# A change to a kernel

A Trainium2 kernel in raw Bass. Each change is traced through the code before it is run; then its result is given, and at the end why.

## The inputs

From the reference program:

~~~python
D_MODEL = 1024
BATCH = 1
SEQ = 256
DEPTH = 1
POOL_WINDOWS = (2, 4, 8, 16)
POOL_GROUPS = 4
POOL_GROUP_DIM = 128
POOL_WIDTH = POOL_GROUPS * POOL_GROUP_DIM
ATTN_HEADS = 8
ATTN_HEAD_DIM = 128
ATTN_WIDTH = ATTN_HEADS * ATTN_HEAD_DIM
KV_DIM = ATTN_HEAD_DIM
IDX_HEADS = 4
IDX_DIM = 64
TOPK_MAX = 256
Q_BLOCK = 128
N_BUCKETS = 32
MAX_DISTANCE = 128
N_MEM = 256
MEM_HEADS = 4
MEM_HEAD_DIM = 128
MEM_WIDTH = MEM_HEADS * MEM_HEAD_DIM
D_FF = -(-8 * D_MODEL // (3 * 256)) * 256
EPS = 1e-6
IN_SPLITS = (POOL_WIDTH, ATTN_WIDTH, KV_DIM, KV_DIM, IDX_HEADS * IDX_DIM, IDX_DIM, IDX_HEADS, D_MODEL, D_MODEL)
IN_WIDTH = sum(IN_SPLITS)
DEPTH_2 = 2
N_A_LAYERS = DEPTH_2 // 2
N_B_LAYERS = DEPTH_2 - N_A_LAYERS
DN_ALPHA = (2.0 * DEPTH_2) ** 0.25
DN_BETA = (8.0 * DEPTH_2) ** -0.25
LN_EPS = 1e-5
FFN_DIM = int(math.ceil(8 * D_MODEL / 3 / 256)) * 256
SGU_HIDDEN = 4 * D_MODEL
SGU_HALF = SGU_HIDDEN // 2
SGU_GROUPS = 8
SGU_GROUP_DIM = SGU_HALF // SGU_GROUPS
def setup_inputs(seed=0):
    out = dict(first_inputs(seed))
    for name, value in second_inputs(seed + 1).items():
        if name != "x":
            out[name + "_2"] = value
    return out
def setup_inputs(seed=0):
    import zlib
    import numpy as np
    out = dict(_drawn_inputs(seed))
    spreads = {}
    factors = {'norm_mix_post': 3.62,
     'pool_scale': 3.472,
     'norm_mem_pre': 4.209,
     'norm_mem_kv': 2.9,
     'norm_mem_post': 4.056,
     'norm_ffn_pre': 3.812,
     'norm_ffn_post': 16.072,
     'rel_table_2': 4.115,
     'sgu_ln_g_2': 8.0,
     'sgu_ln_b_2': 51.23,
     'sgu_b_s_2': 4.786,
     'cmp_b1_2': 24.293}
    for name, (base, spread) in spreads.items():
        noise = np.random.default_rng([zlib.crc32(name.encode()), seed]).standard_normal(out[name].shape)
        drawn = base * np.exp(spread * noise) if base else spread * noise
        out[name] = jnp.asarray(drawn.astype(out[name].dtype))
    for name, factor in factors.items():
        out[name] = (out[name] * factor).astype(out[name].dtype)
    return out
~~~

## The kernel

This version passes the check below. Parts that the changes do not touch are left out, as marked.

~~~python
from contextlib import ExitStack
import numpy as np
import concourse.bass as bass
from concourse import mybir
F32 = mybir.dt.float32
F32R = mybir.dt.float32r
I32 = mybir.dt.int32
ALU = mybir.AluOpType
ACT = mybir.ActivationFunctionType
AX_X = mybir.AxisListType.X
P = 128
D = 1024
S = 256
KD = D // P
DFF = 2816
FC = 256
FSTEPS = DFF // FC
HEADS1, HEADS2 = 8, 16
NCMP = 15
# ... lines 20 to 28 left out
K_ID, K_HOT, K_TRI, K_ICNT, K_BLK, K_CMASK, K_REV, K_END = 0, 128, 640, 896, 960, 964, 996, 1124
# ... lines 30 to 45 left out
    for tb in range(2):
# ... lines 47 to 49 left out
def build(nc, A, out):
    ctx = ExitStack()
    with ctx:
        def sb(name, shape, dt=F32):
            return ctx.enter_context(nc.sbuf_tensor(name, shape, dt))
        def sem(name):
            return ctx.enter_context(nc.semaphore(name))
# ... lines 57 to 61 left out
        st_hi = sb("st_hi", [P, 16, S], F32R)
# ... lines 63 to 65 left out
        silu = sb("silu", [P, 2, FC])
        hidden = sb("hidden", [P, 2, FC])
        res = sb("res", [P, 2, D])
        tmp = sb("tmp", [P, 2, D])
        gb = sb("gb", [P, 2, D])
        con = sb("con", [P, K_END])
        vec = sb("vec", [P, V_END])
        table = sb("table", [P, P])
        sumsq = sb("sumsq", [P, 14])
        stats = sb("stats", [P, 2, 24])
        mv = sb("mv", [P, 2, 2])
# ... lines 77 to 88 stand in the diff
        reverse = con[:, K_REV:K_REV + P]
        def carve(start, *dims):
            n = int(np.prod(dims))
            a = big[:, start:start + n]
            if len(dims) == 2:
                return a.rearrange("p (a b) -> p a b", b=dims[1])
            if len(dims) == 3:
                return a.rearrange("p (a b c) -> p a b c", b=dims[1], c=dims[2])
            if len(dims) == 4:
                return a.rearrange("p (a b c d) -> p a b c d", b=dims[1], c=dims[2], d=dims[3])
            return a
        def view(ap, *dims):
            return bass.AP(ap.tensor, ap.offset, [list(ap.ap[0])] + [list(d) for d in dims])
# ... lines 102 to 131 left out
        bias2 = carve(0, HEADS2, S)
        shifted2 = carve(4096, HEADS2, S)
        q2 = carve(4096, HEADS2 // 2, S)
        k2 = carve(6144, 4, 2, S)
        probT2 = carve(8192, 2, 512)
        v2 = carve(9216, 2, 2, S)
# ... lines 138 to 146 stand in the diff
        cmp_gr = carve(13216, 2, 4, P)
        cmp_w2 = carve(14240, 2, 2, P)
        cmp_x = carve(14752, 2, 256)
        tmpf = tmp[:, :, :].rearrange("p a b -> p (a b)")
        cmp_p = tmpf[:, 0:1024].rearrange("p (x n) -> p x n", n=32)
        cmp_pT = tmpf[:, 1024:2048].rearrange("p (g t) -> p g t", g=4)
# ... lines 153 to 168 left out
        w_used = sem("w_used")
        bank_full = [sem(f"bank_full{b}") for b in range(8)]
        bank_read = [sem(f"bank_read{b}") for b in range(8)]
        hi_rounded = sem("hi_rounded")
# ... lines 173 to 183 left out
        exp_ready = sem("exp_ready")
        prob_ready = sem("prob_ready")
# ... lines 186 to 190 left out
        cmp_f_ready = sem("cmp_f_ready")
        cmp_gr_ready = sem("cmp_gr_ready")
# ... lines 193 to 199 stand in the diff
        pool_step = sem("pool_step")
        out_stored = sem("out_stored")
        unit_loads = []
        unit_len = []
        first = {}
# ... lines 205 to 208 left out
        def unit(w, k0, kt, c0, cols):
# ... lines 210 to 215 left out
        def columns_256(name, w, c0, n):
            first[name] = len(unit_loads)
            for j in range(n):
                unit(w, 0, KD, c0 + 256 * j, 256)
# ... lines 220 to 258 left out
        columns_256("v2", KV, 768, 1)
        columns_256("v2w", KV, 1280, 1)
        for slot in range(2):
            columns_256(("cin", slot), KV, 256 * slot, 1)
            first["cw1", slot] = len(unit_loads)
            for k0 in (0, 8):
                unit(A["cmp_w1_2"][slot], k0, 8, 0, 256)
# ... lines 266 to 274 stand in the diff
        GU = A["w_gate_up"]
        SWIGLU = [(GU[:, 0:DFF], GU[:, DFF:2 * DFF], A["w_down"])]
# ... lines 277 to 286 left out
        def plan(key, bank, split=False, times=1, unit=None):
            use[key] = (bank, fills[bank])
            fills[bank] += times
            if unit is None:
                signal[key] = (bank_full[bank], signals[bank] + 1)
                signals[bank] += times
            else:
                signal[key] = (w_used, unit + 1)
            if split:
                plan_split(key, times)
        def plan_split(key, times=1):
# ... lines 298 to 389 left out
        plan("kc", 5)
        plan(("cg", 1), 0, unit=first["cw1", 1] + 1)
        plan_ffn(3)
        plan("k2", 4, unit=first["k2"])
# ... lines 394 to 414 stand in the diff
        plan_ffn(4)
        def bank(key):
            return ps[:, use[key][0], :]
        def full(key, i=0):
            s, n = signal[key]
            return s, n + i
        def read(key, i=0):
            b, n = use[key]
            return bank_read[b], n + 1 + i
        def is_full(key):
            return bank_full[use[key][0]], 1
        def is_read(key):
            return bank_read[use[key][0]], 1
# ... lines 428 to 452 left out
        ATT0 = {"self": 0, "mem": HEADS1, "nsa": HEADS1 + 4}
        block = ctx.enter_context(nc.Block())
        @block.sync
        def _(sp):
            for tb in range(2):
                sp.dma_start(res[:, tb, :], A["x"][0, tb * P:tb * P + P, :]).then_inc(x_loaded[tb], 16)
            sp.dma_start(ident, A["shape_consts"][:, K_ID:K_ID + P]).then_inc(ident_loaded, 16)
# ... lines 460 to 508 left out
        def _(pe):
            def room(key):
                b, n = use[key]
                if n:
                    pe.wait_ge(bank_read[b], n)
# ... lines 514 to 522 left out
            def features(u, tiles, k0=0, st=None):
                w = weights(u, KD, unit_len[u] // KD)
                for t, (c, o) in enumerate(tiles):
                    for k in range(KD):
                        if st is not None and t == 0 and k % 4 == 0:
                            wait_st(st, k // 4)
                        mm = product(o, [x[:, k, c:c + P] for x in w], [x[:, k0 + k, :] for x in (st_hi, st_lo)],
                                     k == 0, k == KD - 1)
                return mm
# ... lines 532 to 553 left out
            def wait_st(name, q):
                for tb in range(2):
                    pe.wait_ge(*read(("st", name, tb, q)))
# ... lines 557 to 646 left out
            def feature_pairs(name, n, k0=0, st=None):
                for j in range(n):
                    key = (name, j)
                    room(key)
                    features(first[name] + j, [(0, bank(key)[:, 0:S]), (P, bank(key)[:, S:2 * S])],
                             k0, st if j == 0 else None).then_inc(w_used, 1)
# ... lines 653 to 678 left out
            for t in range(HEADS1 + 3):
                h = t
                if h < HEADS1:
# ... lines 682 to 685 left out
                    L = bank(("L1", h))
# ... lines 687 to 690 left out
                if 0 <= h < HEADS1:
                    room(("T1", h))
                    pe.wait_ge(prob_ready, ATT0["self"] + h + 1)
                    T, pr = bank(("T1", h)), prob1[:, h % 3, :]
# ... lines 695 to 698 left out
                if 0 <= h < HEADS1:
                    room(("O1", h))
                    pe.wait_ge(*read(("T1", h)))
                    O, pT = bank(("O1", h)), probT1[:, h % 2, :]
# ... lines 703 to 879 left out
            def cmp_in(slot):
                key = ("cin", slot)
                room(key)
                features(first["cin", slot], [(0, bank(key)[:, 0:S]), (P, bank(key)[:, S:2 * S])]).then_inc(w_used, 1)
            def cmp_hidden(slot):
# ... lines 885 to 889 left out
                for half in range(2):
# ... lines 891 to 894 left out
                    mm.then_inc(w_used, 1)
            def cmp_turn(slot):
# ... lines 897 to 902 left out
                mm.then_inc(*is_full(key))
# ... lines 904 to 917 left out
            mm.then_inc(*is_full("kc"))
            cmp_hidden(1)
            swiglu(3)
            def keys2(name):
                room(name)
                features(first[name], [(0, bank(name)[:, 0:S]), (P, bank(name)[:, S:2 * S])]).then_inc(w_used, 1)
            keys2("k2")
            cmp_turn(1)
# ... lines 926 to 950 stand in the diff
                for f in range(2):
                    mm = pe.matmul(bank("vc")[:, g * 64:g * 64 + 64], cmp_gr[:, f, g, :],
                                   cmp_w2[:, 1, f, 0:64], start=f == 0, stop=f == 1)
            mm.then_inc(*is_full("vc"))
            pe.wait_ge(*read("g2"))
            room("g2T")
            for tb in range(2):
# ... lines 958 to 1031 stand in the diff
            chunked(first["o2"], 2, KD, lambda c, tb: ("y", "nsa", tb, c), tail=True, waits=heads2,
                    ahead=lambda: turn_st("ln4", res, 0, 0))
            swiglu(4, "ln4", res)
        @block.scalar
        def _(act):
            nxt = [0]
            chain = [0]
            def link(ins):
                chain[0] += 1
                ins.then_inc(act_step, 1)
                act.wait_ge(act_step, chain[0])
            def split(u, s, q, n=UNIT):
                act.wait_ge(raw_loaded[s], 32 * (q + 1))
                if not isinstance(u, int) or u >= RING:
                    act.wait_ge(w_used, u - 2)
                act.copy(whi[:, s, 0:n], raw[:, s, 0:n]).then_inc(whi_ready, 1)
            def upto(u):
                while nxt[0] <= min(u, UNITS - 1):
                    n = nxt[0]
                    split(*at(n), unit_len[n])
                    nxt[0] += 1
            def beside(u):
                upto(u + 2)
            def st_out(name, tb, tiles=KD, k0=0):
                for q in range(tiles // 4):
                    key = ("st", name, tb, q)
                    act.wait_ge(*full(key))
                    act.copy(st_hi[:, k0 + 4 * q:k0 + 4 * q + 4, tb * P:tb * P + P],
                             bank(key).rearrange("p (k t) -> p k t", k=4)).then_inc(hi_rounded, 1)
            def square(name, src, tb, junk):
                c = SQ[name, tb]
                act.activation(junk, src, ACT.Square, accum_out=sumsq[:, c:c + 1]).then_inc(sumsq_ready, 1)
# ... lines 1064 to 1132 left out
            for t in range(HEADS1 + 4):
# ... lines 1134 to 1137 left out
                if t < HEADS1:
                    b = t % 3
                    act.wait_ge(max_ready, ATT0["self"] + t + 1)
                    act.activation(prob1[:, b, 0:P], prob1[:, b, 0:P], ACT.Exp, bias=negmax[:, b, 0:1],
                                   accum_out=rowsum[:, b, 0:1])
                    act.activation(prob1[:, b, P:384], prob1[:, b, P:384], ACT.Exp, bias=negmax[:, b, 1:2],
                                   accum_out=rowsum[:, b, 1:2]).then_inc(exp_ready, 1)
# ... lines 1145 to 1315 left out
            def kv_out(name):
                br = int(name[-1] == "w")
                act.wait_ge(*full(name))
                act.copy(v2[:, :, br, :], bank(name).rearrange("p (a b) -> p a b", a=2)).then_inc(*is_read(name))
            def keys_out(name):
                br = int(name[-1] == "w")
                act.wait_ge(*full(name))
                for x in range(2):
                    for y in range(2):
                        mm = act.copy(k2[64 * x:64 * x + 64, y::2, br, :],
                                      bank(name)[64 * y:64 * y + 64, :].rearrange("p (a b) -> p a b", a=2))
                        if (x, y) != (1, 1):
                            link(mm)
                mm.then_inc(*is_read(name))
# ... lines 1330 to 1342 left out
            def cmp_round(slot):
                act.wait_ge(cmp_f_ready, 2 * slot + 1)
                fh = st_hi[:, 8:12, :].rearrange("p a b -> p (a b)")[:, 0:960]
                act.copy(fh, cmp_f[:, :, :].rearrange("p a b -> p (a b)")).then_inc(hi_rounded, 1)
            def cmp_hidden(slot):
                key = ("cg", slot)
                act.wait_ge(*full(key))
                act.copy(cmp_x[0:60, slot, :], bank(key)[0:60, 0:256]).then_inc(*is_read(key))
# ... lines 1351 to 1372 left out
            for j in range(4, 8):
                bias_out(("rev2", j), bias2[:, 2 * j:2 * j + 2, :])
            act.wait_ge(*full("kc"))
            act.copy(kc[:, :, :].rearrange("p a b -> p (a b)"), bank("kc")[:, 0:P]).then_inc(*is_read("kc"))
            beside(first["cw1", 1])
            beside(first["cw1", 1] + 1)
            cmp_hidden(1)
# ... lines 1380 to 1436 stand in the diff
            swiglu(4, "ln4")
        @block.vector
        def _(dve):
            nxt = [0]
            chain = [0]
            def link(ins):
                chain[0] += 1
                ins.then_inc(dve_step, 1)
                dve.wait_ge(dve_step, chain[0])
            def split(u, s, q, n=UNIT):
# ... lines 1447 to 1449 left out
                dve.tensor_tensor(wlo[:, s, 0:n], raw[:, s, 0:n], whi[:, s, 0:n].bitcast(F32),
                                  ALU.subtract).then_inc(wlo_ready, 1)
            def upto(u):
                while nxt[0] <= min(u, UNITS - 1):
                    n = nxt[0]
                    if n not in BY_POOL:
                        split(*at(n), unit_len[n])
                    nxt[0] += 1
            def beside(u):
                upto(u + 2)
            def st_out(name, tb, tiles=KD, k0=0, part=None):
                for q in range(tiles // 4):
# ... lines 1462 to 1464 left out
                    dve.wait_ge(hi_rounded, split_no[key] + 1)
                    hi, lo = (x[:, k0 + 4 * q:k0 + 4 * q + 4, tb * P:tb * P + P] for x in (st_hi, st_lo))
                    dve.tensor_tensor(lo, bank(key).rearrange("p (k t) -> p k t", k=4), hi.bitcast(F32),
                                      ALU.subtract).then_inc(*is_read(key))
# ... lines 1469 to 1474 left out
            def pre_norm(name, src, dst, tb):
                dve.wait_ge(gb_loaded[1], GB1[name])
                y = root(name, tb)
                for (h, a), (_, o) in zip(halves(src, tb), halves(dst, tb)):
                    dve.scalar_tensor_tensor(o, a, y, gb[:, 1, 512 * h:512 * h + 512], ALU.mult,
                                             ALU.mult).then_inc(xn_ready, 1)
            def post_norm_rms(n, name, tb):
                dve.wait_ge(gb_loaded[0], GB0[n])
                y = root(name, tb)
                for h, t in halves(tmp, tb):
                    key = ("y", n, tb, h)
                    dve.scalar_tensor_tensor(t, bank(key), y, gb[:, 0, 512 * h:512 * h + 512], ALU.mult,
                                             ALU.mult).then_inc(*is_read(key))
# ... lines 1488 to 1612 left out
            for t in range(HEADS1 + 4):
                if t < HEADS1:
                    b = t % 3
                    dve.wait_ge(*full(("L1", t)))
                    L = bank(("L1", t))
# ... lines 1618 to 1709 left out
            def swiglu(n):
# ... lines 1711 to 1716 left out
                def hidden_last(tb):
                    key = ("hid_last", n, tb)
                    dve.wait_ge(hi_rounded, split_no[key] + 1)
                    hi, lo = (x[:, 8:10, tb * P:tb * P + P] for x in (st_hi, st_lo))
# ... lines 1721 to 1782 left out
            def um_low(n):
                j = SGU_ORDER[n]
                dve.wait_ge(um_rounded, n + 1)
                hi, lo = (x[:, 2 * j:2 * j + 2, :] for x in (st_hi, st_lo))
# ... lines 1787 to 1823 left out
            def cmp_in(slot):
# ... lines 1825 to 1827 left out
                dve.tensor_tensor(view(cmp_f[:, 0, 0:1], (60, 16), (15, 4), (1, 15)),
                                  view(e[:, 0, 0:1], (1, 16), (P, 4), (8, 15)),
                                  view(pe_vec, (1, 16), (0, 4), (0, 15)), ALU.add).then_inc(cmp_f_ready, 1)
                fh, fl = (x[:, 8:12, :].rearrange("p a b -> p (a b)")[:, 0:960] for x in (st_hi, st_lo))
                dve.wait_ge(hi_rounded, split_no["cf", slot] + 1)
                dve.tensor_tensor(fl, cmp_f[:, :, :].rearrange("p a b -> p (a b)"), fh.bitcast(F32),
                                  ALU.subtract).then_inc(cmp_f_ready, 1)
# ... lines 1835 to 1846 left out
            beside(first["k2"])
            st_out("ln3", 0, k0=8)
            st_out("ln3", 1, k0=8)
            beside(first["k2w"])
            for j in range(4, 8):
                dve.wait_ge(*read(("rev2", j)))
# ... lines 1853 to 1920 stand in the diff
            for tb in range(2):
                sum_out("nsa", tb, 0, False)
            upto(first["ffn", 4])
            post_norm_ln("nsa", "ln4", False, early=True)
# ... lines 1925 to 1927 left out
        def _(pool):
            chain = [0]
            def link(ins):
                chain[0] += 1
                ins.then_inc(pool_step, 1)
                pool.wait_ge(pool_step, chain[0])
# ... lines 1934 to 1945 left out
            def split(u):
# ... lines 1947 to 1950 left out
                pool.tensor_tensor(wlo[:, s, 0:n], raw[:, s, 0:n], whi[:, s, 0:n].bitcast(F32),
                                   ALU.subtract).then_inc(wlo_ready, 1)
# ... lines 1953 to 1963 left out
            pool.dma_start(table[0:32, HEADS1:HEADS1 + HEADS2], A["rel_table_2"]).then_inc(table_loaded, 16)
# ... lines 1965 to 2044 left out
            pool.dma_start(shifted2[:, :, :], bass.AP(bias_rows, HEADS1 * 512,
                                                      [[1, P], [512, HEADS2], [1, S]])).then_inc(bias2_loaded, 16)
# ... lines 2047 to 2052 left out
            pool.memset(cmp_g[:, :, :, :], 0.0).then_inc(zeros_ready, 1)
            layer_norm(("ffn", 2), first["v2"])
            load_norm(3)
# ... lines 2056 to 2081 stand in the diff
            load_norm(5)
            for tb in range(2):
                var_root(("ffn", 4), tb)
_MATRICES = ["x", "mem", "norm_mix_pre", "norm_mem_kv", "norm_mem_pre", "norm_ffn_pre", "norm_mix_post", "w_in", "pool_w", "w_proj_pool", "w_proj_attn", "rel_bias_table",
             "w_out", "norm_mem_post", "w_q_mem", "w_kv_mem", "w_o_mem", "norm_ffn_post", "w_gate_up", "w_down",
             "rel_table_2", "ln_g_2", "ln_b_2", "ffn_w1_2", "ffn_w3_2", "ffn_w2_2", "sgu_w_in_2", "sgu_ln_g_2",
             "sgu_ln_b_2", "sgu_w_s_2", "sgu_w_out_2", "kv_w_2", "cmp_w1_2", "cmp_w2_2", "nsa_w_qg_2", "nsa_w_o_2"]
def _columns(v):
    return np.ascontiguousarray(np.asarray(v).reshape(-1, P).T)
def kernel(**inputs):
# ... lines 2092 to 2095 left out
    parts = [_columns(inputs["pool_scale"])]
# ... lines 2097 to 2101 left out
    A = {name: nc.dram_tensor(f"in_{name}", a.shape, mybir.dt.from_np(a.dtype), kind="ExternalInput").ap()
         for name, a in arrays.items()}
# ... lines 2104 to 2107 left out
~~~

## The check

Each version is built for the chip and then run in the instruction-level simulator with its race detector on. The run must end, and the outputs must be finite and agree with the reference within bounds. A version can fail by a data race, a semaphore race, a deadlock, NaN or inf, wrong values, a read of memory that it has not written, or a refusal by the build. The simulator fills memory that was never written with NaN and refuses most reads of bytes that still belong to an earlier tile.

## Change 1, to the kernel above

~~~diff
--- before.py
+++ after.py
@@ -77,12 +77,12 @@
         meansq = sb("meansq", [P, 48])
         rstd = sb("rstd", [P, 48])
         top8 = sb("top8", [P, 8])
-        rowmax = sb("rowmax", [P, 4, 4])
+        rowmax = sb("rowmax", [P, 6, 4])
         negmax = sb("negmax", [P, 3, 4])
-        rowsum = sb("rowsum", [P, 4, 4])
-        factor = sb("factor", [P, 4, 4])
+        rowsum = sb("rowsum", [P, 6, 4])
+        factor = sb("factor", [P, 6, 4])
         cmp_stat = sb("cmp_stat", [P, 3, 32])
-        big = sb("big", [P, 16000])
+        big = sb("big", [P, 16384])
         ps = ctx.enter_context(nc.psum_tensor("ps", [P, 8, 512], F32))
         bias_rows = nc.dram_tensor("bias_rows", [P, 512], F32)
         ident = con[:, K_ID:K_ID + P]
@@ -138,9 +138,9 @@
         kc = carve(10240, 4, 32)
         vc = carve(10368, 4, 4, 64)
         gate2 = carve(11392, 2, 48)
-        prob2 = carve(11488, 4, 768)
-        probT2b = carve(14560, 2, 256)
-        gateT2 = carve(15072, S)
+        prob2 = carve(11488, 6, 768)
+        probT2b = hidden
+        gateT2 = silu[:, 0, :]
         cmp_e = carve(11488, 4, P)
         cmp_f = carve(12000, 16, 60)
         cmp_g = carve(12960, 2, 4, 32)
@@ -193,7 +193,9 @@
         cmp_exp_in = sem("cmp_exp_in")
         cmp_exp_out = sem("cmp_exp_out")
         cmp_sum_ready = sem("cmp_sum_ready")
-        sums_inverted = sem("sums_inverted")
+        factor_ready = sem("factor_ready")
+        even_scored = sem("even_scored")
+        prob_end_ready = sem("prob_end_ready")
         cmp_p_ready = sem("cmp_p_ready")
         act_step = sem("act_step")
         dve_step = sem("dve_step")
@@ -266,9 +268,9 @@
         swiglu_units(3)
         columns_256("k2", KV, 512, 1)
         columns_256("k2w", KV, 1024, 1)
-        columns_256("q2", A["nsa_w_qg_2"][0], 0, 4)
         first["g2"] = len(unit_loads)
         unit(A["nsa_w_qg_2"][0], 0, KD, D, 48)
+        columns_256("q2", A["nsa_w_qg_2"][0], 0, 4)
         chunks_512("o2", A["nsa_w_o_2"][0], 0, 2, KD)
         swiglu_units(4)
         UNITS = len(unit_loads)
@@ -394,21 +396,25 @@
         plan(("cgT", 1), 6)
         plan("k2w", 5, unit=first["k2w"])
         plan_st("ln3")
+        plan("g2", 0, unit=first["g2"])
+        plan("vc", 7)
+        plan("g2T", 6)
         for j in range(4):
-            plan(("q2", j), j, unit=first["q2"] + j)
-        plan(("Lc", 0), 5)
-        plan(("Lc", 1), 7)
-        plan("g2", 4, unit=first["g2"])
-        plan("vc", 6)
-        plan("g2T", 4)
+            plan(("q2", j), 3, unit=first["q2"] + j)
+        plan(("Lc", 0, 0), 4)
+        plan(("Lc", 0, 1), 5)
         plan(("Tc", 0), 6)
-        plan(("Tc", 1), 7)
-        for h in range(HEADS2):
-            plan(("L2", h, 0), 2 * (h % 2))
-            plan(("L2", h, 1), 2 * (h % 2) + 1)
-            plan(("T2", h), 6 + h % 2)
+        plan(("Lc", 1, 0), 3)
+        plan(("Tc", 1), 3)
         for i in range(HEADS2 // 2):
+            plan(("L2a", i), 0)
+            plan(("L2", 2 * i), 1)
+            plan(("L2", 2 * i + 1), 2)
+            plan(("T2", 2 * i), 6)
+            plan(("T2", 2 * i + 1), 7)
             plan(("T2b", i), 5)
+            if i == 0:
+                plan(("Lc", 1, 1), 5)
             plan(("O2", i), 4, split=True)
         plan_y("nsa", first["o2"], 2)
         plan_st("ln4")
@@ -926,25 +932,107 @@
             keys2("k2w")
             for tb in range(2):
                 transpose_st("ln3", res, tb)
-            feature_pairs("q2", 4, 8, st="ln3")
-            for j in range(4):
-                pe.wait_ge(*read(("q2", j)))
-            for y in range(2):
-                room(("Lc", y))
-            for h in range(HEADS2):
-                g, j, r = h // 4, h % 4, 64 * (h % 2)
-                for tb in range(2):
-                    c = ((g * 2 + tb) * 2 + j // 2) * 16
-                    mm = pe.matmul(bank(("Lc", h % 2))[:, c:c + 16], q2[r:r + 64, h // 2, tb * P:tb * P + P],
-                                   kc[r:r + 64, g, 0:16], start=True, stop=True)
-                if h >= HEADS2 - 2:
-                    mm.then_inc(*is_full(("Lc", h % 2)))
             room("g2")
             w = weights(first["g2"], KD, 48)
             for k in range(KD):
+                if k % 4 == 0:
+                    wait_st("ln3", k // 4)
                 mm = product(bank("g2")[0:48, 0:S], [x[:, k, :] for x in w], [x[:, 8 + k, :] for x in (st_hi, st_lo)],
                              k == 0, k == KD - 1)
             mm.then_inc(w_used, 1)
+            def queries(j, parts=(0, 1)):
+                key = ("q2", j)
+                if 0 in parts:
+                    room(key)
+                mm = features(first["q2"] + j, [(P * x, bank(key)[:, S * x:S * x + S]) for x in parts], 8)
+                if 1 in parts:
+                    mm.then_inc(w_used, 1)
+            def scores2(i):
+                for h in ((2 * i,) if i % 2 == 0 else ()):
+                    pe.wait_ge(*read(("q2", h // 4)))
+                room(("L2a", i))
+                for tb, y in ((0, 0), (1, 1), (1, 0), (0, 1)):
+                    h, n, r = 2 * i + y, P * (tb + 1), 64 * y
+                    if tb:
+                        room(("L2", h))
+                        o = bank(("L2", h))
+                    else:
+                        o = bank(("L2a", i))[:, S * y:S * y + S]
+                        if y:
+                            pe.wait_ge(even_scored, i + 1)
+                    mm = pe.matmul(o.rearrange("p (a b) -> p a b", a=2), q2[r:r + 64, i, tb * P:tb * P + P],
+                                   k2[r:r + 64, i // 2, :, 0:n], start=True, stop=True)
+                    if tb:
+                        mm.then_inc(*is_full(("L2", h)))
+                    elif y == 0:
+                        mm.then_inc(even_scored, 1)
+                mm.then_inc(*is_full(("L2a", i)))
+            def cmp_scores(a):
+                for j in (2 * a, 2 * a + 1):
+                    pe.wait_ge(*read(("q2", j)))
+                for y in range(2):
+                    room(("Lc", a, y))
+                for h in range(8 * a, 8 * a + 8):
+                    g, j, r = h // 4, h % 4, 64 * (h % 2)
+                    key = ("Lc", a, h % 2)
+                    for tb in range(2):
+                        c = (((g % 2) * 2 + tb) * 2 + j // 2) * 16
+                        mm = pe.matmul(bank(key)[:, c:c + 16], q2[r:r + 64, h // 2, tb * P:tb * P + P],
+                                       kc[r:r + 64, g, 0:16], start=True, stop=True)
+                    if h % 8 >= 6:
+                        mm.then_inc(*is_full(key))
+            def cmp_turn_p(a):
+                pe.wait_ge(cmp_p_ready, a + 1)
+                room(("Tc", a))
+                for g in (2 * a, 2 * a + 1):
+                    for tb in range(2):
+                        c = ((g % 2) * 2 + tb) * P
+                        x = (g * 2 + tb) * 4
+                        mm = pe.transpose(bank(("Tc", a))[:, c:c + P],
+                                          cmp_p[:, x:x + 4, :].rearrange("p a b -> p (a b)"), ident)
+                mm.then_inc(*is_full(("Tc", a)))
+            def turn2(i):
+                for h in (2 * i, 2 * i + 1):
+                    pe.wait_ge(prob_ready, ATT0["nsa"] + h + 1)
+                    pe.wait_ge(prob_end_ready, h + 1)
+                    pr = prob2[:, h % 6, :]
+                    room(("T2", h))
+                    T = bank(("T2", h))
+                    for br in range(2):
+                        pe.transpose(T[:, 2 * br * P:2 * br * P + P], pr[:, br * P:br * P + P], ident)
+                        mm = pe.transpose(T[:, (2 * br + 1) * P:(2 * br + 2) * P], pr[:, S + br * S:S + br * S + P],
+                                          ident)
+                    mm.then_inc(*is_full(("T2", h)))
+                key = ("T2b", i)
+                room(key)
+                for h in (2 * i, 2 * i + 1):
+                    pr = prob2[:, h % 6, :]
+                    T = bank(key)[:, S * (h % 2):S * (h % 2) + S]
+                    for br in range(2):
+                        mm = pe.transpose(T[:, br * P:br * P + P], pr[:, S + br * S + P:S + br * S + S], ident)
+                mm.then_inc(*is_full(key))
+            def values2(i):
+                key, g = ("O2", i), i // 2
+                room(key)
+                if i % 4 == 0:
+                    pe.wait_ge(*read("vc"))
+                    pe.wait_ge(*read(("Tc", i // 4)))
+                O = [bank(key)[64 * y:64 * y + 64, :] for y in range(2)]
+                for y in range(2):
+                    pe.matmul(O[y][:, 0:S], vc[:, g, (2 * i + y) % 4, :], cmp_pT[:, g, :], start=True, stop=False)
+                for h in (2 * i, 2 * i + 1):
+                    pe.wait_ge(*read(("T2", h)))
+                for br in range(2):
+                    for y in range(2):
+                        pe.matmul(O[y][:, 0:S], v2[:, 0, br, g * 64:g * 64 + 64],
+                                  probT2[:, y, br * S:br * S + S], start=False, stop=False)
+                pe.wait_ge(*read(("T2b", i)))
+                for br in range(2):
+                    for y in range(2):
+                        mm = pe.matmul(O[y][:, P:S], v2[:, 1, br, g * 64:g * 64 + 64], probT2b[:, y, br * P:br * P + P],
+                                       start=False, stop=br == 1)
+                mm.then_inc(*is_full(key))
+            queries(0)
             pe.wait_ge(cmp_gr_ready, 1)
             room("vc")
             for g in range(4):
@@ -958,74 +1046,28 @@
                 mm = pe.transpose(bank("g2T")[:, 48 * tb:48 * tb + 48], gateT2[0:48, tb * P:tb * P + P],
                                   ident[0:48, 0:48])
             mm.then_inc(*is_full("g2T"))
-            def scores2(i):
-                for tb in range(2):
-                    n = P * (tb + 1)
-                    for h in (2 * i, 2 * i + 1):
-                        key, r = ("L2", h, tb), 64 * (h % 2)
-                        room(key)
-                        pe.matmul(bank(key)[:, 0:2 * n].rearrange("p (a b) -> p a b", a=2),
-                                  q2[r:r + 64, i, tb * P:tb * P + P], k2[r:r + 64, i // 2, :, 0:n], start=True,
-                                  stop=True).then_inc(*is_full(key))
-            def turn2(h):
-                pe.wait_ge(prob_ready, ATT0["nsa"] + h + 1)
-                pr = prob2[:, h % 4, :]
-                room(("T2", h))
-                T = bank(("T2", h))
-                for br in range(2):
-                    pe.transpose(T[:, 2 * br * P:2 * br * P + P], pr[:, br * P:br * P + P], ident)
-                    mm = pe.transpose(T[:, (2 * br + 1) * P:(2 * br + 2) * P], pr[:, S + br * S:S + br * S + P], ident)
-                mm.then_inc(*is_full(("T2", h)))
-                key = ("T2b", h // 2)
-                if h % 2 == 0:
-                    room(key)
-                T = bank(key)[:, S * (h % 2):S * (h % 2) + S]
-                for br in range(2):
-                    mm = pe.transpose(T[:, br * P:br * P + P], pr[:, S + br * S + P:S + br * S + S], ident)
-                if h % 2:
-                    mm.then_inc(*is_full(key))
-            def values2(i):
-                key, g = ("O2", i), i // 2
-                room(key)
-                for h in (2 * i, 2 * i + 1):
-                    pe.wait_ge(*read(("T2", h)))
-                pe.wait_ge(*read(("T2b", i)))
-                O = [bank(key)[64 * y:64 * y + 64, :] for y in range(2)]
-                for y in range(2):
-                    pe.matmul(O[y][:, 0:S], vc[:, g, (2 * i + y) % 4, :], cmp_pT[:, g, :], start=True, stop=False)
-                for br in range(2):
-                    for y in range(2):
-                        pe.matmul(O[y][:, P:S], v2[:, 1, br, g * 64:g * 64 + 64], probT2b[:, y, br * P:br * P + P],
-                                  start=False, stop=False)
-                for br in range(2):
-                    for y in range(2):
-                        mm = pe.matmul(O[y][:, 0:S], v2[:, 0, br, g * 64:g * 64 + 64],
-                                       probT2[:, y, br * S:br * S + S], start=False, stop=br == 1)
-                mm.then_inc(*is_full(key))
             pe.wait_ge(*read("k2"))
             pe.wait_ge(*read("k2w"))
             scores2(0)
+            queries(1)
+            cmp_scores(0)
             scores2(1)
-            pe.wait_ge(cmp_p_ready, 1)
-            for q in range(2):
-                room(("Tc", q))
-                for g in (2 * q, 2 * q + 1):
-                    for tb in range(2):
-                        c = ((g % 2) * 2 + tb) * P
-                        x = (g * 2 + tb) * 4
-                        mm = pe.transpose(bank(("Tc", q))[:, c:c + P],
-                                          cmp_p[:, x:x + 4, :].rearrange("p a b -> p (a b)"), ident)
-                mm.then_inc(*is_full(("Tc", q)))
-            for i in range(HEADS2 // 2):
-                turn2(2 * i)
-                turn2(2 * i + 1)
-                if i + 2 < HEADS2 // 2:
-                    scores2(i + 2)
-                if i == 0:
-                    pe.wait_ge(*read("vc"))
-                    pe.wait_ge(*read(("Tc", 0)))
-                    pe.wait_ge(*read(("Tc", 1)))
+            queries(2)
+            scores2(2)
+            cmp_turn_p(0)
+            turn2(0)
+            queries(3, (0,))
+            scores2(3)
+            queries(3, (1,))
+            values2(0)
+            cmp_scores(1)
+            for i in range(1, HEADS2 // 2):
+                turn2(i)
+                if i + 3 < HEADS2 // 2:
+                    scores2(i + 3)
                 values2(i)
+                if i == 3:
+                    cmp_turn_p(1)
             def heads2(q):
                 for j in range(4 * q + 2, 4 * q + 4):
                     pe.wait_ge(*read(("O2", j)))
@@ -1380,57 +1422,81 @@
             swiglu(3)
             warm_up(ACT.Gelu)
             beside(first["k2"])
+            keys_out("k2")
             cmp_gelu(1)
             beside(first["k2w"])
             st_out("ln3", 0, k0=8)
             st_out("ln3", 1, k0=8)
+            keys_out("k2w")
             warm_up(ACT.Sigmoid)
-            for j in range(4):
-                beside(first["q2"] + j)
+            def queries_out(j):
                 act.wait_ge(*full(("q2", j)))
                 act.mul(q2[:, 2 * j:2 * j + 2, :].rearrange("p a b -> p (a b)"), bank(("q2", j)),
                         0.125).then_inc(*is_read(("q2", j)))
-                if j < 2:
-                    keys_out(("k2", "k2w")[j])
+            def exp2(i):
+                def part(h, x):
+                    b = h % 6
+                    lo = (0, P, S, 2 * S)[x]
+                    n = (P, P, S, S)[x]
+                    return act.activation(prob2[:, b, lo:lo + n], prob2[:, b, lo:lo + n], ACT.Exp,
+                                          bias=rowmax[:, b, x:x + 1], scale=-1.0, accum_out=rowsum[:, b, x:x + 1])
+                for h in (2 * i + 1, 2 * i):
+                    act.wait_ge(*read(("L2", h)))
+                    for x in (2, 3):
+                        part(h, x)
+                act.wait_ge(*read(("L2a", i)))
+                for h in (2 * i, 2 * i + 1):
+                    part(h, 0)
+                    part(h, 1).then_inc(exp_ready, 1)
+            def cmp_exp(a):
+                x = cmp_p[:, 16 * a:16 * a + 16, 0:16]
+                act.wait_ge(cmp_exp_in, a + 1)
+                act.activation(x, x, ACT.Exp).then_inc(cmp_exp_out, 1)
+            def cmp_turned(a):
+                act.wait_ge(*full(("Tc", a)))
+                act.copy(cmp_pT[:, 2 * a:2 * a + 2, :].rearrange("p a b -> p (a b)"),
+                         bank(("Tc", a))).then_inc(*is_read(("Tc", a)))
+            def turned2(i):
+                for h in (2 * i, 2 * i + 1):
+                    act.wait_ge(*full(("T2", h)))
+                    act.copy(probT2[:, h % 2, :], bank(("T2", h))).then_inc(*is_read(("T2", h)))
+            def heads_out(i):
+                act.wait_ge(*full(("O2", i)))
+                act.copy(st_hi[:, i, :], bank(("O2", i))[:, 0:S]).then_inc(hi_rounded, 1)
             beside(first["g2"])
             act.wait_ge(*full("g2"))
             act.copy(gateT2[0:48, :], bank("g2")[0:48, 0:S]).then_inc(*is_read("g2"))
+            beside(first["q2"])
+            queries_out(0)
             act.wait_ge(*full("g2T"))
             act.activation(gate2[:, :, :].rearrange("p a b -> p (a b)"), bank("g2T")[:, 0:96],
                            ACT.Sigmoid).then_inc(*is_read("g2T"))
             warm_up(ACT.Exp)
-            act.wait_ge(cmp_exp_in, 1)
-            act.activation(cmp_p[:, :, 0:16], cmp_p[:, :, 0:16], ACT.Exp).then_inc(cmp_exp_out, 1)
-            def exp2(h):
-                b = h % 4
-                for tb in range(2):
-                    act.wait_ge(*read(("L2", h, tb)))
-                for x in range(4):
-                    lo = (0, P, S, 2 * S)[x]
-                    n = (P, P, S, S)[x]
-                    mm = act.activation(prob2[:, b, lo:lo + n], prob2[:, b, lo:lo + n], ACT.Exp,
-                                        bias=rowmax[:, b, x:x + 1], scale=-1.0, accum_out=rowsum[:, b, x:x + 1])
-                mm.then_inc(exp_ready, 1)
-            def heads_out(i):
-                act.wait_ge(*full(("O2", i)))
-                act.copy(st_hi[:, i, :], bank(("O2", i))[:, 0:S]).then_inc(hi_rounded, 1)
+            beside(first["q2"] + 1)
             exp2(0)
+            queries_out(1)
+            cmp_exp(0)
             exp2(1)
-            for q in range(2):
-                act.wait_ge(*full(("Tc", q)))
-                act.copy(cmp_pT[:, 2 * q:2 * q + 2, :].rearrange("p a b -> p (a b)"),
-                         bank(("Tc", q))).then_inc(*is_read(("Tc", q)))
+            upto(first["o2"])
+            queries_out(2)
+            cmp_turned(0)
             exp2(2)
+            turned2(0)
+            queries_out(3)
             exp2(3)
-            for i in range(HEADS2 // 2):
-                if i:
-                    heads_out(i - 1)
-                for h in (2 * i, 2 * i + 1):
-                    act.wait_ge(*full(("T2", h)))
-                    act.copy(probT2[:, h % 2, :], bank(("T2", h))).then_inc(*is_read(("T2", h)))
-                for h in (2 * i + 4, 2 * i + 5):
-                    if h < HEADS2:
-                        exp2(h)
+            for i in range(1, HEADS2 // 2):
+                heads_out(i - 1)
+                if i == 4:
+                    cmp_turned(1)
+                turned2(i)
+                if i + 3 < HEADS2 // 2:
+                    exp2(i + 3)
+                if i == 1:
+                    cmp_exp(1)
+                if i + 3 == HEADS2 // 2:
+                    upto(first["o2"] + 1)
+                if i + 2 == HEADS2 // 2:
+                    upto(first["o2"] + 2)
             heads_out(HEADS2 // 2 - 1)
             for k in range(4):
                 beside(first["o2"] + k)
@@ -1853,68 +1919,101 @@
             flat = cmp_p[:, :, :]
             link(dve.memset(flat[:, :, 0:16], BIG_NEG))
             link(dve.memset(flat[:, :, 16:32], 0.0))
-            for j in range(4):
-                beside(first["q2"] + j)
             beside(first["g2"])
-            for y in range(2):
-                dve.wait_ge(*full(("Lc", y)))
-                for tb in range(2):
-                    n, c0 = ((7, P + 31), (NCMP, 31))[tb]
-                    mm = dve.tensor_tensor(view(flat[:, 4 * tb + y, 0:1], (256, 4), (64, 2), (1, n)),
-                                           view(bank(("Lc", y))[:, 32 * tb:32 * tb + 1], (64, 4), (16, 2), (1, n)),
-                                           view(bias2[:, y, c0:c0 + 1], (4 * S, 4), (2 * S, 2), (16, n)), ALU.add)
-                    if tb == 0:
-                        link(mm)
-                mm.then_inc(*is_read(("Lc", y)))
-                dve.wait_ge(*read(("Lc", y)))
-            link(dve.tensor_reduce(cmp_stat[:, 0, :], flat[:, :, 0:16], AX_X, ALU.max))
-            dve.tensor_tensor(flat[:, :, 0:16], flat[:, :, 0:16], view(cmp_stat[:, 0, 0:1], (1, 32), (0, 16)),
-                              ALU.subtract).then_inc(cmp_exp_in, 1)
+            beside(first["q2"])
             dve.wait_ge(*full("vc"))
             for j in range(4):
                 mm = dve.tensor_scalar(vc[:, :, j, :], bank("vc")[:, 0:256].rearrange("p (g d) -> p g d", g=4),
                                        con[:, K_BLK + j:K_BLK + j + 1], None, ALU.mult)
             mm.then_inc(*is_read("vc"))
             def max2(i):
-                if i >= 2:
-                    dve.wait_ge(*full(("T2b", i - 2)))
-                for tb in range(2):
-                    n = P * (tb + 1)
-                    for h in (2 * i, 2 * i + 1):
-                        b = h % 4
-                        dve.wait_ge(*full(("L2", h, tb)))
-                        L = bank(("L2", h, tb))
-                        for br in range(2):
-                            lo = S * tb + n * br
-                            mm = dve.tensor_tensor_reduce(prob2[:, b, lo:lo + n], L[:, n * br:n * br + n],
-                                                          bias2[:, h, S - n:S], -1.0, 3e38, ALU.add, ALU.min,
-                                                          rowmax[:, b, 2 * tb + br:2 * tb + br + 1])
-                        mm.then_inc(*is_read(("L2", h, tb)))
+                if i >= 3:
+                    dve.wait_ge(*full(("T2b", i - 3)))
+                def part(h, tb, L):
+                    b, n = h % 6, P * (tb + 1)
+                    for br in range(2):
+                        lo = S * tb + n * br
+                        mm = dve.tensor_tensor_reduce(prob2[:, b, lo:lo + n], L[:, n * br:n * br + n],
+                                                      bias2[:, h, S - n:S], -1.0, 3e38, ALU.add, ALU.min,
+                                                      rowmax[:, b, 2 * tb + br:2 * tb + br + 1])
+                    return mm
+                for h in (2 * i + 1, 2 * i):
+                    dve.wait_ge(*full(("L2", h)))
+                    part(h, 1, bank(("L2", h))).then_inc(*is_read(("L2", h)))
+                dve.wait_ge(*full(("L2a", i)))
+                part(2 * i, 0, bank(("L2a", i))[:, 0:S])
+                part(2 * i + 1, 0, bank(("L2a", i))[:, S:2 * S]).then_inc(*is_read(("L2a", i)))
             def heads_out(i):
                 key = ("O2", i)
                 dve.wait_ge(hi_rounded, split_no[key] + 1)
                 dve.tensor_tensor(st_lo[:, i, :], bank(key)[:, 0:S], st_hi[:, i, :].bitcast(F32),
                                   ALU.subtract).then_inc(*is_read(key))
-            dve.wait_ge(cmp_exp_out, 1)
-            link(dve.tensor_reduce(cmp_stat[:, 1, :], flat[:, :, 0:16], AX_X, ALU.add))
-            dve.reciprocal(cmp_stat[:, 2, :], cmp_stat[:, 1, :]).then_inc(cmp_sum_ready, 1)
-            def invert(i):
+            def cmp_in_exp(a):
+                part = flat[:, 16 * a:16 * a + 16, 0:16]
+                for y in range(2):
+                    key = ("Lc", a, y)
+                    dve.wait_ge(*full(key))
+                    for tb in range(2):
+                        n, c0 = ((7, P + 31), (NCMP, 31))[tb]
+                        mm = dve.tensor_tensor(view(flat[:, 16 * a + 4 * tb + y, 0:1], (256, 2), (64, 2), (1, n)),
+                                               view(bank(key)[:, 32 * tb:32 * tb + 1], (64, 2), (16, 2), (1, n)),
+                                               view(bias2[:, 8 * a + y, c0:c0 + 1], (4 * S, 2), (2 * S, 2), (16, n)),
+                                               ALU.add)
+                        if tb == 0:
+                            link(mm)
+                    mm.then_inc(*is_read(key))
+                    dve.wait_ge(*read(key))
+                link(dve.tensor_reduce(cmp_stat[:, 0, 16 * a:16 * a + 16], part, AX_X, ALU.max))
+                dve.tensor_tensor(part, part, view(cmp_stat[:, 0, 16 * a:16 * a + 1], (1, 16), (0, 16)),
+                                  ALU.subtract).then_inc(cmp_exp_in, 1)
+            def cmp_sum(a):
+                dve.wait_ge(cmp_exp_out, a + 1)
+                x = slice(16 * a, 16 * a + 16)
+                link(dve.tensor_reduce(cmp_stat[:, 1, x], flat[:, x, 0:16], AX_X, ALU.add))
+                dve.reciprocal(cmp_stat[:, 2, x], cmp_stat[:, 1, x]).then_inc(cmp_sum_ready, 1)
+            def factors2(i):
                 for h in (2 * i, 2 * i + 1):
+                    b = h % 6
                     dve.wait_ge(exp_ready, HEADS1 + h + 1)
-                    dve.reciprocal(factor[:, h % 4, :], rowsum[:, h % 4, :]).then_inc(sums_inverted, 1)
-            max2(0)
-            max2(1)
-            invert(0)
-            for i in range(HEADS2 // 2):
-                if i + 1 < HEADS2 // 2:
-                    invert(i + 1)
-                if i:
-                    heads_out(i - 1)
+                    if h == 0:
+                        dve.wait_ge(*read("g2T"))
+                    link(dve.reciprocal(factor[:, b, :], rowsum[:, b, :]))
+                    fac = factor[:, b, :].rearrange("p (a c) -> p a c", a=2)
+                    dve.tensor_tensor(fac, fac, gate2[:, :, 3 * h + 1:3 * h + 3], ALU.mult).then_inc(factor_ready, 1)
+                    dve.wait_ge(factor_ready, h + 1)
+                    seg = prob2[:, b, 2 * S:3 * S]
+                    dve.tensor_scalar(seg, seg, factor[:, b, 3:4], None, ALU.mult).then_inc(prob_end_ready, 1)
+            def turned2(i):
                 dve.wait_ge(*full(("T2b", i)))
                 dve.tensor_copy(probT2b[:, :, :].rearrange("p a b -> p (a b)"),
                                 bank(("T2b", i))).then_inc(*is_read(("T2b", i)))
+            max2(0)
+            beside(first["q2"] + 1)
+            factors2(0)
+            cmp_in_exp(0)
+            max2(1)
+            cmp_sum(0)
+            factors2(1)
+            max2(2)
+            upto(first["o2"])
+            turned2(0)
+            factors2(2)
+            max2(3)
+            for i in range(1, HEADS2 // 2):
+                turned2(i)
+                if i + 3 < HEADS2 // 2:
+                    max2(i + 3)
+                if i == 1:
+                    cmp_in_exp(1)
+                if i == 2:
+                    cmp_sum(1)
+                heads_out(i - 1)
                 if i + 2 < HEADS2 // 2:
-                    max2(i + 2)
+                    factors2(i + 2)
+                if i + 3 == HEADS2 // 2:
+                    upto(first["o2"] + 1)
+                if i + 2 == HEADS2 // 2:
+                    upto(first["o2"] + 2)
             heads_out(HEADS2 // 2 - 1)
             beside(first["o2"])
             beside(first["o2"] + 1)
@@ -2056,26 +2155,29 @@
             layer_norm(("ffn", 3), first["k2"])
             load_norm(4)
             flat = cmp_p[:, :, :]
-            pool.wait_ge(cmp_sum_ready, 1)
-            pool.wait_ge(*read("g2T"))
-            fac = view(cmp_stat[:, 2, 0:1], (8, 4), (4, 2), (1, 4))
-            link(pool.tensor_tensor(fac, fac, view(gate2[:, 0, 0:1], (12, 4), (48, 2), (3, 4)), ALU.mult))
-            link(pool.tensor_tensor(flat[:, :, 0:16], flat[:, :, 0:16], view(cmp_stat[:, 2, 0:1], (1, 32), (0, 16)),
-                                    ALU.mult))
-            for tb in range(2):
-                part = view(flat[:, 4 * tb, 0:1], (256, 4), (32, 4), (1, 16))
-                mm = pool.tensor_tensor(part, part, view(con[:, K_CMASK + 16 * tb:K_CMASK + 16 * tb + 1], (0, 4), (0, 4),
-                                                         (1, 16)), ALU.mult)
-                if tb == 0:
-                    link(mm)
-            mm.then_inc(cmp_p_ready, 1)
+            def cmp_weights(a):
+                pool.wait_ge(cmp_sum_ready, a + 1)
+                if a == 0:
+                    pool.wait_ge(*read("g2T"))
+                part = flat[:, 16 * a:16 * a + 16, 0:16]
+                fac = view(cmp_stat[:, 2, 16 * a:16 * a + 1], (8, 2), (4, 2), (1, 4))
+                link(pool.tensor_tensor(fac, fac, view(gate2[:, 0, 24 * a:24 * a + 1], (12, 2), (48, 2), (3, 4)),
+                                        ALU.mult))
+                link(pool.tensor_tensor(part, part, view(cmp_stat[:, 2, 16 * a:16 * a + 1], (1, 16), (0, 16)), ALU.mult))
+                for tb in range(2):
+                    part = view(flat[:, 16 * a + 4 * tb, 0:1], (256, 2), (32, 4), (1, 16))
+                    mm = pool.tensor_tensor(part, part, view(con[:, K_CMASK + 16 * tb:K_CMASK + 16 * tb + 1], (0, 2),
+                                                             (0, 4), (1, 16)), ALU.mult)
+                    if tb == 0:
+                        link(mm)
+                mm.then_inc(cmp_p_ready, 1)
             for h in range(HEADS2):
-                b = h % 4
-                pool.wait_ge(sums_inverted, h + 1)
-                fac = factor[:, b, :].rearrange("p (a c) -> p a c", a=2)
-                link(pool.tensor_tensor(fac, fac, gate2[:, :, 3 * h + 1:3 * h + 3], ALU.mult))
-                for x in range(4):
-                    seg = prob2[:, b, (0, P, S, 2 * S)[x]:(P, S, 2 * S, 3 * S)[x]]
+                b = h % 6
+                if h in (2, 8):
+                    cmp_weights(h // 8)
+                pool.wait_ge(factor_ready, h + 1)
+                for x in range(3):
+                    seg = prob2[:, b, (0, P, S)[x]:(P, S, 2 * S)[x]]
                     mm = pool.tensor_scalar(seg, seg, factor[:, b, x:x + 1], None, ALU.mult)
                 mm.then_inc(prob_ready, 1)
             layer_norm("nsa", first["ffn", 4])
~~~

### Trace

1. Hunks in order.
   - Buffers: `rowmax`, `rowsum` and `factor` go from 4 to 6 slots, and `big` from 16000 to 16384 columns.
   - Views: `prob2` has 6 slots, `probT2b` becomes `hidden`, and `gateT2` becomes `silu[:, 0, :]`.
   - Semaphores: `sums_inverted` goes; `factor_ready`, `even_scored` and `prob_end_ready` come.
   - Units: `g2` moves ahead of `q2`.
   - Plan: g2 bank 0, vc 7, g2T 6, q2 3, Lc(0,·) 4 and 5, Tc0 6, Lc(1,0) 3, Tc1 3, L2a 0, L2 1 and 2, T2 6 and 7, T2b 5, Lc(1,1) 5 inside i == 0, O2 4.
   - PE: new helpers, a pipeline three pairs deep, compressed scores in two halves.
   - ACT: `keys_out` earlier, split `exp2`, new order.
   - DVE: split `max2`, `cmp_in_exp`, `cmp_sum`, `factors2`, `turned2`.
   - Pool: `cmp_weights(a)` at h = 2 and 8, and three segments per head.

2. Space and carving. `prob2` occupies 11488 + 6·768 = 16096 columns, within 16384. `big` grows by 1536 bytes per partition and the three small buffers by 96 bytes together. The total cannot be formed from the printed lines. Slots 3 to 5 lie over `cmp_gr`, `cmp_w2` and `cmp_x`. Slots 2 and 3 are first written by `max2(1)`, and its L2 banks fill after the vc matmuls on PE. The Trainium skill's page on TensorE says matmuls complete in program order, so the readers of those bytes have finished.

3. Does `hidden` as `probT2b` meet a live reader? DVE writes it in `turned2(i)` after `full(("T2b", i))`. PE issues `turn2(i)` after `values2(i - 1)`, the last reader of the previous contents. For i = 0 the earlier users belong to swiglu(3), ahead of the ln3 transposes. `gateT2` is written after g2 is full, and g2 waits for the ln3 pieces. Both aliases hold.

4. Row tiles in one bank. In `scores2(0)` the matmul (tb 0, y 0) writes bank 0 columns 0:256 from rows 0:64, and (0, 1) writes columns 256:512 from rows 64:128. Two different row tiles on one bank could collide. Between them stands `pe.wait_ge(even_scored, i + 1)`, and the first matmul does `mm.then_inc(even_scored, 1)`. For i = 0 the value is 1, for i = 7 it is 8. The tb 1 products go to banks 2 and 1. `cmp_scores` keeps even heads in one bank and odd heads in the other. No collision is left.

5. Slots of `prob2`. `max2(3)` writes slots 0 and 1 again and waits for `full(("T2b", 0))`, which comes after all transposes of heads 0 and 1. `max2(7)` writes slots 14 % 6 = 2 and 3 and waits for T2b(4), heads 8 and 9, the same slots. The factor slots follow the same chain, since PE waits for `prob_ready` before transposing.

6. Factors. DVE scales columns 512:768 and increments `prob_end_ready`; Pool scales 0:128, 128:256 and 256:512 and increments `prob_ready`. PE waits for both. `gate2` is covered by `if h == 0: dve.wait_ge(*read("g2T"))`.

7. Start of the pipeline. PE runs scores2(0), queries(1), cmp_scores(0), scores2(1), queries(2), scores2(2), cmp_turn_p(0), turn2(0). DVE runs max2(0), factors2(0), cmp_in_exp(0), max2(1), cmp_sum(0), factors2(1), max2(2), turned2(0). Pool takes heads 0 and 1, then `cmp_weights(0)`, whose `cmp_sum_ready` 1 comes from cmp_sum(0). ACT's cmp_exp(0) follows exp2(0) and queries_out(1), both already possible. Every wait here is met, so turn2(0) and values2(0) are reached.

8. Bank 5, by count. Let N be the fills and reads before `("Lc", 0, 1)`, and F its full signals. The plan gives:
   - Lc(0,1): fill N, full F+1, read N+1.
   - T2b(0): fill N+1, full F+2, read N+2.
   - Lc(1,1): fill N+2, full F+3, read N+3, through `if i == 0: plan(("Lc", 1, 1), 5)`.
   - T2b(1): fill N+3, full F+4.

   Is the PE order the same? turn2(0) fills T2b(0), then after values2(0) `cmp_scores(1)` fills Lc(1,1), then `turn2(1)` fills T2b(1). The order agrees.

9. Who reads Lc(1,1) before T2b(1) is written? PE in turn2(1) runs `room(key)` for `("T2b", 1)`, so it waits for `bank_read[5]` ≥ N+3. Reads N+1 and N+2 come from cmp_in_exp(0) and turned2(0). Read N+3 can only come from `mm.then_inc(*is_read(key))` in `cmp_in_exp(1)` on DVE.

10. Where does DVE issue `cmp_in_exp(1)`? The loop body at i = 1 is `turned2(i)`, then `max2(i + 3)`, then `if i == 1: cmp_in_exp(1)`. `turned2(1)` begins with `dve.wait_ge(*full(("T2b", 1)))`, that is `bank_full[5]` ≥ F+4. After `cmp_scores(1)` the semaphore stands at F+3. The fourth increment comes from the last transpose in turn2(1), behind the room wait of step 9. DVE waits for PE and PE waits for DVE.

11. Can something else break the circle? DVE's queue is in order and the wait stands in its stream, so nothing later on DVE runs. ACT reads neither Lc(1,1) nor T2b(1) and never increments `bank_read[5]` here; its `cmp_exp(1)` waits for `cmp_exp_in` 2 from the same blocked call. Pool has no PSUM access. `max2(4)` would be blocked too, because scores2(4) comes after turn2(1) on PE. The `room` body is printed, `if n: pe.wait_ge(bank_read[b], n)`, so the wait is real.

12. Remaining places. Tc1 in bank 3 follows Lc(1,0) and is asked for after values2(3), later than any point reached. In values2 the last `stop` covers only columns P:S, so columns 0:P never carry a stop. The PSUM page says that flag has no observable effect on hardware; what the simulator makes of it is not stated. Unit order g2, q2, o2 matches PE's `w_used` increments, and query 3 increments only with part 1.

13. Weighing. The row-tile pair, the aliases and the slot reuse are ordered. The circle on bank 5 stands on every schedule: PE in turn2(1) needs the read of Lc(1,1), which DVE has placed behind its wait for T2b(1). It is met before any output is formed. The space total and the missing stop are only possible faults. The forecast is a deadlock at the second pair of heads.

Verdict before the run: it deadlocks (chance of passing: 3 in 100).

### Result

The version deadlocked.

~~~text
DeadlockException: Deadlock detected!
simulate(): machine quiescent with 39 timeline(s) still parked — deadlock:
  core 0 I-553: parked on SemWait { wait: SyncWait { sync_type: semaphore, id: 119, ant_name: Some("wlo_ready"), wait_mode: sem_ge_imm, wait_value: Some(208), wait_reg: None }, receive_overhead_ns: 0 }
  core 0 I-5575: parked on SemWait { wait: SyncWait { sync_type: semaphore, id: 134, ant_name: Some("bank_read5"), wait_mode: sem_ge_imm, wait_value: Some(67), wait_reg: None }, receive_overhead_ns: 29 }
  core 0 I-7363: parked on SemWait { wait: SyncWait { sync_type: semaphore, id: 131, ant_name: Some("bank_read2"), wait_mode: sem_ge_imm, wait_value: Some(26), wait_reg: None }, receive_overhead_ns: 8 }
[cut]
~~~

## Trying a fix

Steps 9 and 10 found this fault. PE's likely park is I-5575, `bank_read5` ≥ 67, the room of T2b(1); likely ACT's I-7363, `bank_read2` ≥ 26, trails through `exp2(4)`. The list is cut. `cmp_in_exp(1)` has to precede DVE's `turned2(1)`.

~~~diff
--- before.py
+++ after.py
@@ -2000,10 +2000,9 @@
             factors2(2)
             max2(3)
+            cmp_in_exp(1)
             for i in range(1, HEADS2 // 2):
                 turned2(i)
                 if i + 3 < HEADS2 // 2:
                     max2(i + 3)
-                if i == 1:
-                    cmp_in_exp(1)
                 if i == 2:
                     cmp_sum(1)
~~~

`max2(3)` needs only `scores2(3)`, and PE reaches `cmp_scores(1)` through `values2(0)` with reads that DVE and ACT have already issued. The third read of bank 5 then precedes `turn2(1)`. `cmp_exp(1)`, `cmp_sum(1)` and `cmp_weights(1)` keep their order, and no count changes. The columns 0:P of O2 without a `stop`, and a race that the deadlock hid, remain as risks. Chance of passing: 82 in 100.

The patched version passed the check.

The run confirms that the patched version passes; it was not run on a chip. The patch cures the circle and keeps every part of the change. It gives up nothing: DVE could never finish `turned2(1)` or `max2(4)` ahead of the second compressed half, since the first needs the T2b(1) fill in `turn2(1)`, which waits for that half's read, and the second needs `scores2(4)`, which PE issues after it. The forecast's "`max2(3)` needs only `scores2(3)`" is false: it also waits for `full(("T2b", 0))`, which `turned2(0)` has already passed.

## Why change 1 failed

The rule comes from the code: each engine's stream takes its waits in order, so the read that frees a bank may not stand behind a wait for that bank's later fill. In the kernel before the change all Lc reads stood ahead of every T2b wait, which protected these lines. A chip would hang too (not run).

The trace in hindsight. The forecast was right by the right cause. Steps 8 to 10 decided it: bank 5's fill order against DVE's call order.

Step 2 is false in "Slots 3 to 5 lie over `cmp_gr`, `cmp_w2` and `cmp_x`". Those views span columns 13216 to 15264. Slot 2 is 13024 to 13792, slot 3 ends at 14560, slot 4 at 15328, so slots 2 to 4 lie over them and slot 5 over none. Its conclusion about order still holds.

The patched version keeps the `stop` pattern that step 12 left open and the space growth of step 2, so neither fails the check. Step 3 placed the last uses of `hidden` partly on left-out swiglu lines.

To carry over. When a change puts another tile into a PSUM bank's rotation, compare the bank's planned fill order with the order in which the reading engine issues its reads. A read placed behind a wait for a later fill of that bank closes a circle.
